# A change to a kernel

A Trainium2 kernel in Tile. Each change is traced through the code before it is run; then its result is given, and at the end why.

## The inputs

From the reference program:

~~~python
D_MODEL = 1024
BATCH = 1
SEQ = 1024
DEPTH = 1
CHUNK = 64
Q_BLOCK = 128
CONV_WIDTH = D_MODEL // 2
CONV_K = 3
DA_HEADS = 4
DA_HEAD_DIM = 64
DA_V_DIM = 2 * DA_HEAD_DIM
DA_QK_WIDTH = 2 * DA_HEADS * DA_HEAD_DIM
DA_V_WIDTH = DA_HEADS * DA_V_DIM
D_FF = 2816
ROPE_THETA = 10000.0
NORM_EPS = 1e-6
LAMBDA_STD = 0.1
IN_SPLITS = [CONV_WIDTH, CONV_WIDTH, CONV_WIDTH, DA_QK_WIDTH, DA_QK_WIDTH, DA_V_WIDTH, D_MODEL, D_MODEL]
IN_WIDTH = sum(IN_SPLITS)
kernel_name = "hybrid_conv_diffattn_macaron_block"
_drawn_inputs = setup_inputs
def setup_inputs(seed: int = 0) -> dict:
    key = jax.random.key(seed)
    ks = jax.random.split(key, 24)
    f32 = jnp.float32
    def w(k, shape, fan_in):
        return jax.random.normal(k, shape, f32) * (fan_in ** -0.5)
    def gain(k, shape):
        return 1.0 + 0.02 * jax.random.normal(k, shape, f32)
    L = DEPTH
    return {
        "x": jax.random.normal(ks[0], (BATCH, SEQ, D_MODEL), f32),
        "norm_ffn1": gain(ks[1], (L, D_MODEL)),
        "ffn1_gate": w(ks[2], (L, D_MODEL, D_FF), D_MODEL),
        "ffn1_up": w(ks[3], (L, D_MODEL, D_FF), D_MODEL),
        "ffn1_down": w(ks[4], (L, D_FF, D_MODEL), D_FF),
        "norm_mix": gain(ks[5], (L, D_MODEL)),
        "w_in": w(ks[6], (L, D_MODEL, IN_WIDTH), D_MODEL),
        "b_gate": 0.01 * jax.random.normal(ks[7], (L, 2 * D_MODEL), f32),
        "conv_w": w(ks[8], (L, CONV_K, CONV_WIDTH), CONV_K),
        "w_conv_out": w(ks[9], (L, CONV_WIDTH, D_MODEL), CONV_WIDTH),
        "lambda_q1": LAMBDA_STD * jax.random.normal(ks[10], (L, DA_HEAD_DIM), f32),
        "lambda_k1": LAMBDA_STD * jax.random.normal(ks[11], (L, DA_HEAD_DIM), f32),
        "lambda_q2": LAMBDA_STD * jax.random.normal(ks[12], (L, DA_HEAD_DIM), f32),
        "lambda_k2": LAMBDA_STD * jax.random.normal(ks[13], (L, DA_HEAD_DIM), f32),
        "subln_g": gain(ks[14], (L, DA_V_DIM)),
        "w_attn_out": w(ks[15], (L, DA_V_WIDTH, D_MODEL), DA_V_WIDTH),
        "w_o": w(ks[16], (L, D_MODEL, D_MODEL), D_MODEL),
        "norm_ffn2": gain(ks[17], (L, D_MODEL)),
        "ffn2_gate": w(ks[18], (L, D_MODEL, D_FF), D_MODEL),
        "ffn2_up": w(ks[19], (L, D_MODEL, D_FF), D_MODEL),
        "ffn2_down": w(ks[20], (L, D_FF, D_MODEL), D_FF),
        "norm_final": gain(ks[21], (D_MODEL,)),
    }
def setup_inputs(seed=0):
    import zlib
    import numpy as np
    out = dict(_drawn_inputs(seed))
    spreads = {}
    factors = {'norm_ffn1': 4.77,
     'b_gate': 26.346,
     'lambda_q1': 200.0,
     'subln_g': 41.768,
     'norm_ffn2': 21.657,
     'norm_final': 20.915,
     'lambda_q2': 43.28,
     'lambda_k2': 8.0}
    for name, (base, spread) in spreads.items():
        noise = np.random.default_rng([zlib.crc32(name.encode()), seed]).standard_normal(out[name].shape)
        drawn = base * np.exp(spread * noise) if base else spread * noise
        out[name] = __import__('jax').numpy.asarray(drawn.astype(out[name].dtype))
    for name, factor in factors.items():
        out[name] = (out[name] * factor).astype(out[name].dtype)
    return out
~~~

## The kernel

This version passes the check below. Parts that the changes do not touch are left out, as marked.

~~~python
import math
from collections import deque
from contextlib import ExitStack
import numpy as np
import concourse.bass as bass
import concourse.tile as tile
from concourse import mybir
from concourse._compat import with_exitstack
from concourse.masks import make_identity
F32 = mybir.dt.float32
F32R = mybir.dt.float32r
AF = mybir.ActivationFunctionType
ALU = mybir.AluOpType
AX = mybir.AxisListType
P = 128
SEQ = 1024
TH = 512
D = 1024
DFF = 2816
NFP = DFF // 256
NWP = 20
EPS = 1e-6
HEADS = 4
LAM_INIT = 0.8 - 0.6 * math.exp(-0.3 * 0)
NEG_BIG = -1.5e38
C_G1, C_GM, C_G2, C_GF = 0, 8, 16, 24
C_BG = 32
C_CW = 48
C_SUB = 60
C_N = 61
ORDER = (2, 1, 7, 6, 4, 5, 3)
A_STEPS = {7: (((0, 0), (0, 0), (1, 0), -1),), 6: (((0, 0), (1, 1), (0, 0), -1),), 5: (((1, 0), (1, 0), (1, 1), 1),)}
A_POST = {6: (((0, 1), (0, 1), (0, 0), -1),)}
A_USE = {1: (0, 0), 2: (0, 1), 3: (0, 1), 4: (1, 1), 5: (1, 0), 6: (0, 0), 7: (0, 0)}
B_STEPS = {7: (((0, 1), (1, 1), (0, 1), -1),), 6: (((0, 0), (0, 1), (0, 0), 1),),
           4: (((1, 0), (1, 0), (0, 0), -1),), 5: (((0, 0), (1, 1), (0, 0), -1),)}
B_USE = {1: (0, 0), 2: (1, 0), 3: (1, 1), 4: (1, 0), 5: (0, 0), 6: (0, 0), 7: (0, 1), 9: (0, 1)}
CHAIN = {2: "z", 1: "x", 7: "w", 6: "x", 4: "w", 5: "x", 3: "x"}
HEADS_OF = (2, 1, 7)
TAKES = {2: (0, 0), 1: (0, 0), 7: (1, 1), 6: (1, 0), 4: (1, 0), 5: (1, 1), 3: (0, 1)}
LAST = {(0, 0): 1, (1, 0): 4, (1, 1): 5, (0, 1): 3}
A_FIRST = {2: (0, 1), 1: (0, 0), 7: (1, 0), 6: (1, 1)}
C_FIRST = {2: (0, 0), 7: (1, 1), 6: (1, 0), 3: (0, 1)}
PLAIN = {(0, 0): 1, (1, 0): 2, (0, 1): 9, (1, 1): 3}
class Operands:
    def __init__(self, k):
        self.k = k
        self.made = {}
        self.left = {}
    def plan(self, i):
        if i in self.left or i in self.made:
            return
        self.left[i] = deque()
        def first():
            self.left[i].extend(self.tiles(i))
        self.left[i].append(None)
        def step():
            l = self.left[i]
            if not l:
                return
            if l[0] is None:
                l.popleft()
                first()
            l.popleft()()
        for _ in range(self.pieces(i)):
            self.k.bg.append(step)
    def get(self, i):
        if i not in self.left and i not in self.made:
            self.plan(i)
        l = self.left[i]
        if l and l[0] is None:
            l.popleft()
            l.extend(self.tiles(i))
        while l:
            l.popleft()()
        return self.made[i]
class Blocks(Operands):
    def __init__(self, k, nk):
        super().__init__(k)
        self.nk = nk
        self.q = [[None, None], [None, None]]
    def pieces(self, i):
        return self.nk
    def tiles(self, i):
        k = self.k
        hi, lo = self.made[i] = (k.t("Q", [P, self.nk, TH], F32R), k.t("Q", [P, self.nk, TH], F32R))
        def one(c):
            for dst, a, b, sign in B_STEPS.get(i, ()):
                d, a, b = (self.q[x][t][:, c, :] for x, t in (dst, a, b))
                k.tt(d, a, b, ALU.add if sign > 0 else ALU.subtract)
            x, t = B_USE[i]
            k.split(self.q[x][t][:, c, :], hi[:, c], lo[:, c], key="b")
        return [lambda c=c: one(c) for c in range(self.nk)]
class Stream(Operands):
    def __init__(self, k, src, chunks):
        super().__init__(k)
        self.src, self.chunks = src, chunks
        self.raw = {}
    def load(self, x):
        i, c = x
        j0, j1 = self.chunks[c]
        r = self.raw[x] = self.k.t("Q", [P, j1 - j0, TH], F32R)
        self.k.nc.sync.dma_start(r.bitcast(F32), self.src[i][:, j0:j1, :])
    def spans(self, x):
        j0, j1 = self.chunks[x[1]]
        return [slice(a, min(a + 2, j1 - j0)) for a in range(0, j1 - j0, 2)]
    def pieces(self, x):
        return len(self.spans(x))
    def tiles(self, x):
        k = self.k
        lo = self.raw.pop(x)
        hi = k.t("Q", list(lo.shape), F32R)
        self.made[x] = hi, lo
        return [lambda s=s: k.split(lo[:, s].bitcast(F32), hi[:, s], lo[:, s], key="b") for s in self.spans(x)]
class K:
    BUFS = {"Q": 19, "A": 4, "F": 4, "C": 10}
    AHEAD = 4
    BG = 4
    HP = 400
    def __init__(self, ctx, tc, io):
        self.tc = tc
        self.nc = tc.nc
        self.io = io
        self.n = 0
        ep = lambda **kw: ctx.enter_context(tc.tile_pool(**kw))
        self.sb = ep(name="sb", bufs=1)
        self.psum = ep(name="psum", bufs=1, space=bass.MemoryType.PSUM)
        self.dram = ep(name="dram", bufs=1, space=bass.MemoryType.DRAM)
        self.acc = {}
        self.queue = deque()
        self.bg = deque()
        self.rot = self.na = 0
        self.halves = deque()
        self.fixed = False
    def t(self, tag, shape, dtype=F32, bufs=None):
        self.n += 1
        return self.sb.tile(shape, dtype, tag=tag, name=f"{tag}_{self.n}", bufs=bufs or self.BUFS.get(tag, 1))
    def C(self, dtype=F32):
        return self.t("C", [P, TH], dtype)
    PS_BUFS = {"ps": 1, "sc": 2, "ot": 1, "at": 2}
    def ps(self, tag="ps"):
        self.n += 1
        w = SEQ if tag == "sc" else TH
        return self.psum.tile([P, w], F32, tag=tag, name=f"{tag}_{self.n}", bufs=self.PS_BUFS[tag])
    def psd(self):
        kind = ("sc", "at", "sc", "ps", "half", "ot", "half", "at")[self.rot % 8]
        self.rot += 1
        if kind == "half":
            return self.halves.popleft()
        r = self.ps(kind)
        if kind == "sc":
            self.halves.append(r[:, TH:])
            return r[:, :TH]
        return r
    def dt(self, name, shape):
        return self.dram.tile(shape, F32, tag=name, name=name)
    def submit(self, prep, run):
        self.queue.append((run, prep()))
        if len(self.queue) > self.AHEAD:
            self.step()
    def step(self):
        run, a = self.queue.popleft()
        run(a)
    def flush(self):
        while self.queue:
            self.step()
        self.rot, self.halves = 0, deque()
    def background(self, n=None):
        for _ in range(min(len(self.bg), n or self.BG)):
            self.bg.popleft()()
    def share(self, key, frac):
        a = self.acc.get(key, 0.0) + frac
        hit = a >= 1.0 - 1e-9
        self.acc[key] = a - 1.0 if hit else a
        return hit
    def tt(self, out, a, b, op, pool=0.0, key="tt"):
        e = self.nc.gpsimd if self.share(key, pool) else self.nc.vector
        e.tensor_tensor(out, a, b, op)
    def split(self, src, hi, lo, hi_act=1.0, lo_pool=0.0, key="s"):
        if self.share(key + "h", hi_act):
            self.nc.scalar.copy(hi, src)
        else:
            self.nc.vector.tensor_copy(hi, src)
        self.tt(lo, src, hi.bitcast(F32), ALU.subtract, lo_pool, key + "l")
    def a_sums(self, steps, get):
        for dst, a, b, sign in steps:
            self.tt(get(*dst), get(*a), get(*b), ALU.add if sign > 0 else ALU.subtract)
    def make_a(self, i, get, nk):
        self.na += 1
        o = self.t("AF"[self.na % 2], [P, 2, nk, P], F32R)
        self.split(get(*A_USE[i]), o[:, 0], o[:, 1], key="a")
        return o
    def mm3(self, ps, a, b, nk, first=True):
        hi, lo = b
        mm = lambda *x, **kw: self.nc.tensor.matmul(*x, skip_group_check=True, **kw)
        for k in range(nk):
            mm(ps, a[:, 0, k], hi[:, k], start=first and k == 0, stop=False)
            mm(ps, a[:, 0, k], lo[:, k], start=False, stop=False)
            mm(ps, a[:, 1, k], hi[:, k], start=False, stop=k == nk - 1)
    def load_raw(self, src):
        r = self.t("Q", [P, 2, 8, P])
        self.nc.sync.dma_start(r, src)
        return r
    def pair_jobs(self, raw, B, done, single=None):
        nc = self.nc
        C, bank = {}, {}
        def job(n, i):
            def prep():
                get = lambda o, k: raw[:, o, 4 * k : 4 * k + 4, :]
                self.a_sums(A_STEPS.get(i, ()), get)
                a = self.make_a(i, get, 4)
                self.a_sums(A_POST.get(i, ()), get)
                return a
            def run(a):
                b = B.get(i)
                if i in HEADS_OF:
                    bank[CHAIN[i]] = self.psd()
                ps = bank[CHAIN[i]]
                self.mm3(ps, a, b, 4, i in HEADS_OF)
                if n + 1 < len(ORDER):
                    B.plan(ORDER[n + 1])
                self.background()
                o, t = TAKES[i]
                if (o, t) not in C and LAST[o, t] == i and single is not None:
                    single(o, t, ps)
                    return
                if (o, t) not in C:
                    C[o, t] = self.C()
                    nc.scalar.copy(C[o, t], ps)
                else:
                    nc.vector.tensor_tensor(C[o, t], C[o, t], ps, ALU.add)
                if LAST[o, t] == i:
                    done(o, t, C[o, t])
            return prep, run
        return [job(n, i) for n, i in enumerate(ORDER)]
    def plain_jobs(self, raws, B, dones):
        made, acc = {}, {}
        def job(x, o, t, n, kk):
            def prep():
                if t == 0:
                    self.na += 1
                    a = made[x, o, kk] = self.t("AF"[self.na % 2], [P, 2, 4, P], F32R)
                    self.split(raws[x][:, o, 4 * kk : 4 * kk + 4, :], a[:, 0], a[:, 1], key="pa")
                return made[x, o, kk]
            def run(a):
                hi, lo = B.get(PLAIN[kk, t])
                if n == 0:
                    acc[x, o, t] = self.psd()
                ps = acc[x, o, t]
                mm = self.nc.tensor.matmul
                for q in range(4):
                    mm(ps, a[:, 0, q], hi[:, q], start=n == q == 0, stop=False)
                    mm(ps, a[:, 0, q], lo[:, q], start=False, stop=False)
                    mm(ps, a[:, 1, q], hi[:, q], start=False, stop=n == 1 and q == 3)
                self.background()
                if n == 1:
                    c = self.C()
                    self.nc.scalar.copy(c, ps)
                    dones[x](o, t, c)
            return prep, run
        return [job(x, o, t, n, kk) for t in range(2) for n, kk in enumerate((t, 1 - t)) for x in range(len(raws)) for o in range(2)]
    def two(self, a, b):
        return [x for ab in zip(a, b) for x in ab]
    def res(self, nks, W, B, key, h, scale, done, ahead=None, pre=None):
        nc = self.nc
        bank = {}
        steps = [(i, c) for i in ORDER for c in range(len(nks))]
        end = len(nks) - 1
        def job(m, i, c, j):
            nk = nks[c]
            get = lambda o, k: W(o, k, c)[:, :nk, j * P : (j + 1) * P]
            both = lambda o, k: W(o, k, c)[:, :nk, j * P : (j + 2) * P]
            def prep():
                if m == 0 and j == 0:
                    B.get(key(i, c))
                if j == 0 and m + 1 < len(steps):
                    B.plan(key(*steps[m + 1]))
                if j % 2 == 0:
                    self.a_sums(A_STEPS.get(i, ()), both)
                a = self.make_a(i, get, nk)
                if j % 2:
                    self.a_sums(A_POST.get(i, ()), lambda o, k: W(o, k, c)[:, :nk, (j - 1) * P : (j + 1) * P])
                return a
            def run(a):
                b = B.get(key(i, c))
                if m == j == 0:
                    self.fixed = True
                if c == 0 and i in HEADS_OF:
                    if CHAIN[i] == "x":
                        if j % 2 == 0:
                            bank["sc"] = self.ps("sc")
                        bank["x", j] = bank["sc"][:, j % 2 * TH : (j % 2 + 1) * TH]
                    else:
                        bank[CHAIN[i], j] = self.ps(("at", "ps", "at", "ot")[j])
                ps = bank[CHAIN[i], j]
                self.mm3(ps, a, b, nk, c == 0 and i in HEADS_OF)
                self.background(2 if i in (2, 1, 7, 6) else None)
                if c < end:
                    return
                o, t = TAKES[i]
                hs = h[o][t][:, j, :]
                nc.vector.scalar_tensor_tensor(hs, ps, scale, hs, ALU.mult, ALU.add)
                if i == 4:
                    done(0, 0, j)
                if LAST[o, t] == i != 1:
                    done(o, t, j)
                if m == len(steps) - 1 and j == 3:
                    self.fixed, self.rot, self.halves = False, 0, deque()
            return prep, run
# ... lines 310 to 318 left out
    def add_square(self, st, t, sq):
        if t not in st:
            st[t] = [sq, 1]
            return
        a = st[t][0]
        if st[t][1] == 1:
            self.nc.vector.scalar_tensor_tensor(a, a, D * EPS / P, sq, ALU.add, ALU.add)
        else:
            self.tt(a, a, sq, ALU.add)
        st[t][1] += 1
    def rstd(self, ps, n, width):
        nc = self.nc
        y = self.C()[:, :width]
        v = self.C()[:, :width]
        nc.scalar.activation(y, ps, AF.Abs_reciprocal_sqrt, scale=1.0 / n)
        nc.vector.scalar_tensor_tensor(v, ps, 0.5 / n, y, ALU.mult, ALU.mult)
        nc.vector.tensor_tensor(v, v, y, ALU.mult)
        nc.vector.scalar_tensor_tensor(v, v, -1.5, y, ALU.add, ALU.mult)
        return v
    def rstd_light(self, ps, n):
        nc = self.nc
        y, v, a = self.C(), self.C(), self.C()
        nc.scalar.activation(y, ps, AF.Abs_reciprocal_sqrt, bias=self.eps, scale=1.0 / n)
        nc.vector.tensor_scalar(v, ps, 0.5 / n, 0.5 * EPS, ALU.mult, ALU.add)
        nc.scalar.activation(a, y, AF.Square)
        nc.gpsimd.tensor_tensor(v, a, v, ALU.mult)
        nc.vector.scalar_tensor_tensor(a, v, -1.5, y, ALU.add, ALU.mult)
        return a
    def setup(self):
        nc = self.nc
        self.cst = self.t("cst", [P, C_N])
        nc.sync.dma_start(self.cst, self.io["consts"])
        self.ones = self.t("ones", [P, P])
        nc.vector.memset(self.ones, 1.0)
        self.eps = self.t("eps", [P, 1])
        nc.vector.memset(self.eps, EPS)
        self.ng = self.t("ng", [P, 32])
        nc.vector.tensor_scalar(self.ng, self.cst[:, 0:32], -1.0, None, ALU.mult)
    def ffn_loads(self, wg, wu):
        return [self.load_raw(wg[0]), self.load_raw(wu[0])]
    def ffn_in(self, raws, B, wg, wu, gd, j0=0):
        nc = self.nc
        for j in range(j0, NFP):
            rg, ru = raws
            G = {}
            def gate_done(o, t, c, G=G):
                G[o, t] = c
                nc.scalar.activation(c, c, AF.Silu)
            def gate_single(o, t, ps, G=G):
                G[o, t] = self.C()
                nc.scalar.activation(G[o, t], ps, AF.Silu)
            def up_done(o, t, c, G=G, j=j):
                self.tt(G[o, t], G[o, t], c, ALU.mult)
                self.finished(G, o, t, gd, j)
            def up_single(o, t, ps, G=G, j=j):
                nc.vector.tensor_tensor(G[o, t], G[o, t], ps, ALU.mult)
                self.finished(G, o, t, gd, j)
# ... lines 376 to 396 left out
    CH = ((0, 3), (3, 7), (7, 11))
    def ffn_out(self, hsrc, gd, wd, done, pre=None):
        nc = self.nc
        h = done.h = [[None, None], [None, None]]
        B = Stream(self, gd, self.CH)
        W = {}
        def ahead(i, c):
            B.load((i, c))
            if i in A_FIRST:
                o, kk = A_FIRST[i]
                j0, j1 = self.CH[c]
                W[o, kk, c] = self.t("Q", [P, j1 - j0, TH])
                nc.sync.dma_start(W[o, kk, c], wd[kk, o, :, j0:j1, :])
            if i in C_FIRST and c == 1:
                o, t = C_FIRST[i]
                h[o][t] = self.t("Q", [P, 4, TH])
                nc.sync.dma_start(h[o][t], hsrc[o][t])
        self.res([b - a for a, b in self.CH], lambda *x: W[x], B, lambda i, c: (i, c), h, 0.5, done, ahead, pre)
    def load_h(self, src):
        h = [[None, None], [None, None]]
        for t in range(2):
            for o in range(2):
                h[o][t] = self.t("Q", [P, 4, TH])
                self.nc.sync.dma_start(h[o][t], src[o][t])
        return h
class Finish:
    def __init__(self, k, gcol, spill):
        self.k, self.gcol, self.spill = k, gcol, spill
        self.h = None
        self.st, self.cnt = {}, {0: 0, 1: 0}
        self.B = Blocks(k, 4)
# ... lines 428 to 446 left out
    def scale(self, t):
        k = self.k
        ps = k.ps() if k.fixed else k.psd()
        with k.tc.high_priority(offset=k.HP):
            k.nc.tensor.matmul(ps, k.ones, self.st[t][0], start=True, stop=True)
            self.r = k.rstd(ps, D, TH)
    def apply(self, t, a, b):
        u = self.B.q[a][t][:, b, :]
        with self.k.tc.high_priority(offset=self.k.HP):
            self.k.tt(u, u, self.r, ALU.mult)
    def after(self, t):
        for i in (1, 2) if t == 0 else (3, 9, 7):
            self.B.plan(i)
class Start:
# ... lines 461 to 464 left out
        raws = [k.t("Q", [P, 2, 8, P]) for _ in range(2)]
        self.st, self.r, self.s, self.A, self.acc, self.G = {}, {}, {}, {}, {}, {}
        self.B = Blocks(k, 4)
        self.B.q = self.h
# ... lines 469 to 483 left out
        self.raws = raws
    WARM = 20
    def gain(self, o, j, neg=False):
        c = C_G1 + 4 * o + j
        return (self.k.ng if neg else self.k.cst)[:, c : c + 1]
    def operand(self, o, t, js):
        nc = self.k.nc
        hi, lo = self.s[o, t]
        for j in js:
            src = self.h[o][t][:, j]
            nc.scalar.activation(hi[:, j], src, AF.Copy, scale=self.gain(o, j))
            nc.vector.scalar_tensor_tensor(lo[:, j], src, self.gain(o, j), hi[:, j].bitcast(F32), ALU.mult, ALU.subtract)
    def squares(self, o, t):
        k, nc = self.k, self.k.nc
        for j in range(4):
            sq = k.C()
            nc.scalar.activation(sq, self.h[o][t][:, j], AF.Square)
            k.add_square(self.st, t, sq)
    def norm(self, t):
        k, nc = self.k, self.k.nc
        ps = self.sc[1][:, :TH] if t == 0 else k.ps("at")
        nc.tensor.matmul(ps, k.ones, self.st[t][0], start=True, stop=True)
        self.r[t] = k.rstd(ps, D, TH)
    def apply(self, t, o):
        for j in range(4):
            u = self.h[o][t][:, j]
            self.k.nc.vector.scalar_tensor_tensor(u, u, self.gain(o, j, True), self.r[t], ALU.mult, ALU.mult)
    def weights(self, x, o, kk):
        k = self.k
        k.na += 1
        a = self.A[x, o, kk] = k.t("AF"[k.na % 2], [P, 2, 4, P], F32R)
        k.split(self.raws[x][:, o, 4 * kk : 4 * kk + 4, :], a[:, 0], a[:, 1], key="pa")
    def mm(self, x, o, t, kk):
        k = self.k
        if kk == 0:
            if t == 1 and x == 0:
                self.acc[x, o] = self.sc[1 - o][:, TH:]
            else:
                self.acc[x, o] = k.ps({(0, 1, 0): "ps", (0, 1, 1): "ot", (1, 1, 1): "ps"}.get((t, x, o), "at"))
        ps, a, (hi, lo) = self.acc[x, o], self.A[x, o, kk], self.s[kk, t]
        for q in range(4):
            for n, (y, z) in enumerate(((0, hi), (0, lo), (1, hi))):
                k.nc.tensor.matmul(ps, a[:, y, q], z[:, q], start=kk == q == n == 0, stop=kk == 1 and q == 3 and n == 2)
    def ev(self, x, o, t):
        k, nc = self.k, self.k.nc
        c = k.C()
        nc.vector.scalar_tensor_tensor(c, self.acc.pop((x, o)), -1.0, self.r[t], ALU.mult, ALU.mult)
        if x == 0:
            nc.scalar.activation(c, c, AF.Silu)
            self.G[o, t] = c
        else:
            g = self.G[o, t]
            k.tt(g, g, c, ALU.mult)
            k.finished(self.G, o, t, self.gd, 0)
    def run(self, load):
        k = self.k
        XO = [(0, 0), (0, 1), (1, 0), (1, 1)]
        B = self.B.get
        self.sc = [k.ps("sc"), k.ps("sc")]
        for _ in range(self.WARM):
            k.nc.tensor.matmul(self.sc[0][:, :P], k.ones, k.ones, start=True, stop=True)
        self.operand(0, 0, (0, 1))
        self.weights(0, 0, 0)
        self.operand(0, 0, (2, 3))
        self.mm(0, 0, 0, 0)
        for x, o in XO[1:]:
            self.weights(x, o, 0)
            self.mm(x, o, 0, 0)
        self.squares(0, 0)
        self.operand(1, 0, range(4))
        for o in range(2):
            self.weights(0, o, 1)
        self.mm(0, 0, 0, 1)
        self.squares(1, 0)
        for o in range(2):
            self.weights(1, o, 1)
        self.operand(0, 1, range(4))
        self.squares(0, 1)
        self.norm(0)
        self.mm(0, 1, 0, 1)
        self.operand(1, 1, range(4))
        self.squares(1, 1)
        raws = load()
        self.mm(1, 0, 0, 1)
        self.ev(0, 0, 0)
        self.ev(0, 1, 0)
        self.mm(1, 1, 0, 1)
        self.ev(1, 0, 0)
        self.ev(1, 1, 0)
        for x, o in XO[:2]:
            self.mm(x, o, 1, 0)
        self.apply(0, 0)
        self.norm(1)
        for x, o in XO[2:]:
            self.mm(x, o, 1, 0)
        B(1)
        self.apply(0, 1)
        self.mm(*XO[0], 1, 1)
        B(2)
        for x, o in XO[1:]:
            self.mm(x, o, 1, 1)
        self.apply(1, 1)
        for x, o in XO:
            self.ev(x, o, 1)
        self.apply(1, 0)
        self.B.plan(7)
        return raws
class FinishMix(Finish):
    def __init__(self, k, gcol, spill):
        super().__init__(k, gcol, spill)
        self.ud = {x: k.dt(f"ud{x[0]}{x[1]}", [P, 4, TH]) for x in ((0, 1),)}
    def apply(self, t, a, b):
        super().apply(t, a, b)
        if (a, t) in self.ud:
            self.k.nc.sync.dma_start(self.ud[a, t][:, b, :], self.B.q[a][t][:, b, :])
class FinishOut(Finish):
    def apply(self, t, a, b):
        super().apply(t, a, b)
        self.k.nc.sync.dma_start(self.k.io["out"][a, t, :, b, :], self.B.q[a][t][:, b, :])
    def after(self, t):
        pass
class Mixer:
    def __init__(self, k):
        self.k = k
        d = k.dt
        self.qk = {(w, p): d(f"qk{w}{p}", [4, 64, SEQ]) for w in "qk" for p in range(2)}
        self.vd = [d(f"vd{h}", [P, SEQ]) for h in range(HEADS)]
        self.yd = [[d(f"yd{a}{t}", [P, 2, TH]) for t in range(2)] for a in range(2)]
        self.od = [[d(f"od{a}{t}", [P, 2, TH]) for t in range(2)] for a in range(2)]
        self.gd = [[d(f"gd{w}{j}", [P, 4, TH]) for j in range(4)] for w in range(2)]
        self.zd = [d(f"zd{j}", [P, SEQ]) for j in range(4)]
    def constants(self):
        k, nc = self.k, self.k.nc
        self.ident = k.t("ident", [P, P])
        make_identity(nc, self.ident)
        mm = k.C()
        nc.gpsimd.memset(mm[:, 0:192], 0.0)
        nc.gpsimd.memset(mm[0:1, 0:64], 1.0)
        nc.gpsimd.memset(mm[0:1, 128:192], NEG_BIG)
        self.mask = k.t("msk", [P, 192], F32R)
        nc.vector.tensor_copy(self.mask, mm[:, 0:192])
        lam = k.C()
        lv = k.C()[:, 0:256]
        nc.sync.dma_start(lv, k.io["lambdas"])
        nc.vector.tensor_tensor(lam[:, 0:64], lv[:, 0:64], lv[:, 64:128], ALU.mult)
        nc.vector.tensor_tensor(lam[:, 64:128], lv[:, 128:192], lv[:, 192:256], ALU.mult)
        ls = k.t("lams", [P, 4])
        nc.vector.tensor_reduce(ls[:, 0:2], lam[:, 0:128].rearrange("p (a b) -> p a b", b=64), AX.X, ALU.add)
        nc.scalar.activation(ls[:, 2:4], ls[:, 0:2], AF.Exp)
        self.nlam = k.t("nlam", [P, 1])
        nc.vector.tensor_tensor(self.nlam, ls[:, 3:4], ls[:, 2:3], ALU.subtract)
        nc.vector.tensor_scalar(self.nlam, self.nlam, LAM_INIT, None, ALU.subtract)
        self.gsub = k.t("gsub", [P, 1])
        nc.vector.tensor_scalar(self.gsub, k.cst[:, C_SUB : C_SUB + 1], -(1.0 - LAM_INIT), None, ALU.mult)
    def rope_done(self, which, p):
        k, nc = self.k, self.k.nc
        X = {}
        def done(o, t, c):
            X[o, t] = c
            if (1 - o, t) not in X:
                return
            x1, x2 = X[0, t], X[1, t]
            cos, sin = self.cs[:, 0, t * TH : (t + 1) * TH], self.cs[:, 1, t * TH : (t + 1) * TH]
            b, d = k.C(), k.C()
            tt = k.tt
            tt(b, x2, sin, ALU.mult)
            tt(d, x1, sin, ALU.mult)
            tt(x1, x1, cos, ALU.mult)
            tt(x2, x2, cos, ALU.mult)
            tt(x1, x1, b, ALU.subtract)
            tt(x2, x2, d, ALU.add)
            dst = self.qk[which, p]
            for hh, x in ((0, x1), (1, x2)):
                for c4 in range(4):
                    nc.sync.dma_start(dst[c4, 32 * hh : 32 * hh + 32, t * TH : (t + 1) * TH], x[32 * c4 : 32 * c4 + 32, :])
        return done
    def v_done(self, p):
        def done(o, t, c):
            self.k.nc.sync.dma_start(self.vd[2 * p + o][:, t * TH : (t + 1) * TH], c)
        return done
    def conv_done(self, j):
        k, nc = self.k, self.k.nc
        X, Z = {}, {}
        def done(o, t, c):
            X[o, t] = c
            if (1 - o, t) not in X:
                return
            z = Z[t] = k.t("C", [P, TH + 2])
            k.tt(z[:, 2:], X[1, t], X[0, t], ALU.mult)
            if len(Z) < 2:
                return
            nc.gpsimd.memset(Z[0][:, 0:2], 0.0)
            nc.vector.tensor_copy(Z[1][:, 0:2], Z[0][:, TH:])
            w = lambda a: k.cst[:, C_CW + 3 * j + a : C_CW + 3 * j + a + 1]
            for th in range(2):
                zc, z = X[0, th], Z[th]
                nc.scalar.mul(zc, z[:, 2:], w(2))
                nc.vector.scalar_tensor_tensor(zc, z[:, 1 : TH + 1], w(1), zc, ALU.mult, ALU.add)
                nc.vector.scalar_tensor_tensor(zc, z[:, 0:TH], w(0), zc, ALU.mult, ALU.add)
                nc.sync.dma_start(self.zd[j][:, th * TH : (th + 1) * TH], zc)
        return done
    def bg_done(self, jp):
        k, nc = self.k, self.k.nc
        def done(o, t, c):
            zc = k.C()
            nc.sync.dma_start(zc, self.zd[2 * jp + o][:, t * TH : (t + 1) * TH])
            k.tt(c, c, zc, ALU.mult)
            nc.sync.dma_start(self.yd[jp][t][:, o, :], c)
        return done
    def gate_bias(self, w, j, o):
        c = C_BG + 8 * w + j + 4 * o
        return self.k.cst[:, c : c + 1]
    def gate_done(self, w, j):
        k, nc = self.k, self.k.nc
        def done(o, t, c):
            if w == 0:
                nc.scalar.activation(c, c, AF.Sigmoid, bias=self.gate_bias(w, j, o))
            nc.sync.dma_start(self.gd[w][j][:, 2 * o + t, :], c)
        return done
    PAIRS = ([("g", 0, j) for j in range(4)]
             + [("k", 0), ("q", 0), ("v", 0), ("k", 1), ("q", 1), ("v", 1)]
             + [("c", 0), ("c", 1), ("b", 0), ("c", 2), ("c", 3), ("b", 1)]
             + [("g", 1, j) for j in range(4)])
    def loads(self):
        k = self.k
        r = [k.load_raw(k.io["w_in"][0]), k.load_raw(k.io["w_in"][1])]
        self.cs = k.t("Q", [P, 2, SEQ])
        k.nc.sync.dma_start(self.cs, k.io["rope"])
        return r
    def done(self, idx):
        pr = self.PAIRS[idx]
        return {"k": lambda: self.rope_done("k", pr[1]), "q": lambda: self.rope_done("q", pr[1]),
                "v": lambda: self.v_done(pr[1]), "c": lambda: self.conv_done(pr[1]),
                "b": lambda: self.bg_done(pr[1]), "g": lambda: self.gate_done(pr[1], pr[2])}[pr[0]]()
    def head(self, h):
        k, nc = self.k, self.k.nc
        p, c0 = h // 2, 2 * (h % 2)
        kst = k.t("Q", [P, 2, SEQ], F32R)
        v = k.t("Q", [P, 2, 8, P], F32R)
        self.kv[h] = (kst, v)
        for s in range(2):
            kds = []
            for a in range(2):
                kd = k.C()
                for r in range(2):
                    nc.sync.dma_start(kd[64 * r : 64 * r + 64, :], self.qk["k", p][c0 + s][:, a * TH : (a + 1) * TH])
                kds.append(kd)
            yield
            for a, kd in enumerate(kds):
                ks = kst[:, s, a * TH : (a + 1) * TH]
                nc.scalar.copy(ks, kd)
                nc.gpsimd.tensor_tensor(ks[64:128], kd[64:128], ks[64:128].bitcast(F32), ALU.subtract)
                yield
        vraws = []
        for a in range(2):
            vraws.append(k.C())
            nc.sync.dma_start(vraws[a], self.vd[h][:, a * TH : (a + 1) * TH])
        yield
        for a, vraw in enumerate(vraws):
            tp = k.ps("at")
            for b in range(4):
                nc.tensor.transpose(tp[:, b * P : (b + 1) * P], vraw[:, b * P : (b + 1) * P], self.ident)
            src = tp.rearrange("p (b n) -> p b n", n=P)
            k.split(src, v[:, 0, 4 * a : 4 * a + 4], v[:, 1, 4 * a : 4 * a + 4], 1.0, 0.0, "v")
            yield
    def load_q(self, h, qp):
        k, nc = self.k, self.k.nc
        p, c0 = h // 2, 2 * (h % 2)
        qraw = k.t("C", [P, 2, 256])
        for r in range(2):
            nc.sync.dma_start(qraw[64 * r : 64 * r + 64], self.qk["q", p][c0 : c0 + 2, :, qp * 256 : (qp + 1) * 256].rearrange("s f n -> f s n"))
        qs = self.qs[h, qp] = k.t("A", [P, 2, 2, 256], F32R)
        yield
        nc.scalar.copy(qs[:, 0], qraw)
        nc.gpsimd.tensor_tensor(qs[:, 1], qraw, qs[:, 0].bitcast(F32), ALU.subtract)
    def score(self, h, qp, qb, s):
        k, nc = self.k, self.k.nc
        qs, kst = self.qs[h, qp], self.kv[h][0]
        n = (2 * qp + qb + 1) * P
        sc = k.ps("sc")
        for a in range(0, n, TH):
            w = min(TH, n - a)
            for hl in range(2):
                nc.tensor.matmul(sc[:, a : a + w], qs[:, hl, s, qb * P : (qb + 1) * P], kst[:, s, a : a + w],
                                 start=hl == 0, stop=hl == 1 and a + w < n)
        nc.tensor.matmul(sc[:, n - 64 : n], self.mask[:, 0:128], self.mask[:, 128:192], start=False, stop=True)
        self.sc[h, qp, qb, s] = sc[:, :n]
    def peak(self, h, qp, qb, s):
        k, nc = self.k, self.k.nc
        sc = self.sc[h, qp, qb, s]
        if s == 0:
            self.e[h, qp, qb] = k.t("Q", [P, 2, SEQ]), k.t("sm", [P, 8], bufs=4)
        sm = self.e[h, qp, qb][1]
        nc.vector.tensor_reduce(sm[:, s : s + 1], sc, AX.X, ALU.max)
    def expo(self, h, qp, qb, s):
        k, nc = self.k, self.k.nc
        sc = self.sc.pop((h, qp, qb, s))
        e, sm = self.e[h, qp, qb]
        nc.scalar.mul(sm[:, 2 + s : 3 + s], sm[:, s : s + 1], -0.125)
        nc.scalar.activation(e[:, s, : sc.shape[1]], sc, AF.Exp, bias=sm[:, 2 + s : 3 + s], scale=0.125, accum_out=sm[:, 4 + s : 5 + s])
    def scaled(self, h, qp, qb):
        k, nc = self.k, self.k.nc
        e, sm = self.e[h, qp, qb]
        n = (2 * qp + qb + 1) * P
        nc.vector.reciprocal(sm[:, 6:7], sm[:, 4:5])
        nc.gpsimd.tensor_scalar(e[:, 0, :n], e[:, 0, :n], sm[:, 6:7], 1.0, ALU.mult, ALU.mult)
    def combine(self, h, qp, qb):
        k, nc = self.k, self.k.nc
        e, sm = self.e[h, qp, qb]
        n = (2 * qp + qb + 1) * P
        nc.vector.reciprocal(sm[:, 7:8], sm[:, 5:6])
        nc.vector.tensor_tensor(sm[:, 7:8], sm[:, 7:8], self.nlam, ALU.mult)
        nc.vector.scalar_tensor_tensor(e[:, 0, :n], e[:, 1, :n], sm[:, 7:8], e[:, 0, :n], ALU.mult, ALU.add)
    def turn(self, h, qp, i):
        k, nc = self.k, self.k.nc
        if i > qp:
            return
        tp = k.ps("at").rearrange("p (b q n) -> p b q n", b=2, q=2)
        for b in range(2):
            for qb in range(2):
                if not (i == qp and b == 1 and qb == 0):
                    e = self.e[h, qp, qb][0]
                    nc.tensor.transpose(tp[:, b, qb], e[:, 0, (2 * i + b) * P : (2 * i + b + 1) * P], self.ident)
        self.tp[h, qp, i] = tp
    def turned(self, h, qp, i):
        k = self.k
        if i > qp:
            return
        tp = self.tp.pop((h, qp, i))
        at = self.at[h, qp, i] = k.t("A", [P, 2, 2, 2, P], F32R)
        if i == qp:
            for b in range(2):
                k.split(tp[:, b, b:], at[:, 0, b, b:], at[:, 1, b, b:], 1.0, 0.0, "at")
            for qb in range(2):
                self.e.pop((h, qp, qb))
        else:
            k.split(tp, at[:, 0], at[:, 1], 1.0, 0.0, "at")
    def av(self, h, qp, i):
        k, nc = self.k, self.k.nc
        if i > qp:
            return
        at = self.at.pop((h, qp, i))
        v = self.kv[h][1]
        if i == 0:
            self.ot[h, qp] = k.ps("ot")[:, :256]
        ot = self.ot[h, qp]
        for b in range(2):
            f = 1 if i == qp and b == 1 else 0
            for m, (x, y) in enumerate(((0, 0), (0, 1), (1, 0))):
                nc.tensor.matmul(ot[:, f * P :], v[:, x, 2 * i + b], at[:, y, b, f:].rearrange("p q n -> p (q n)"),
                                 start=i == 0 and b == 0 and m == 0, stop=i == qp and b == 1 and m == 2)
    def result(self, h, qp):
        k, nc = self.k, self.k.nc
        osb = k.C()[:, :256]
        nc.scalar.activation(osb, self.ot.pop((h, qp)), AF.Copy)
        q0 = (qp % 2) * 256
        nc.sync.dma_start(self.od[h // 2][qp // 2][:, h % 2, q0 : q0 + 256], osb)
    def settle(self):
        if self.ready is not None:
            self.ready()
            self.ready = None
    def attend(self, fill, late):
        self.tp, self.at, self.ot = {}, {}, {}
        units = [(h, qp) for h in range(HEADS) for qp in (range(4) if h % 2 == 0 else range(3, -1, -1))]
        for i, _ in enumerate(self.head(0)):
            if i in self.FIRST:
                fill()
        for _ in self.load_q(*units[0]):
            pass
        empty = iter(())
        nxt = empty
        last = None
        for n in range(len(units) + 2):
            u = units[n] if n < len(units) else None
            p = units[n - 1] if 0 < n <= len(units) else None
            on = lambda f, x, *a: f(*x, *a) if x is not None else None
            ql = self.load_q(*units[n + 1]) if n + 1 < len(units) else empty
            if n % 4 == 1 and n // 4 + 1 < HEADS:
                nxt = self.head(n // 4 + 1)
            next(nxt, None)
            if n >= 13:
                next(late, None)
            next(ql, None)
            on(self.score, u, 0, 0)
            self.settle()
            fill()
            on(self.peak, u, 0, 0)
            on(self.expo, u, 0, 0)
# ... lines 872 to 880 left out
            on(self.scaled, u, 0)
            fill()
            next(nxt, None)
            if n >= 13:
                next(late, None)
            on(self.score, u, 1, 0)
            self.settle()
# ... lines 888 to 916 left out
    def plain(self, idxs, f):
        k, nc = self.k, self.k.nc
        H = {(0, 0): f.B.get(1), (1, 0): f.B.get(2), (1, 1): f.B.get(3)}
# ... lines 920 to 928 left out
        def weights(i, o):
            if i not in raw:
                raw[i] = k.load_raw(k.io["w_in"][i])
            r = []
            for kk in range(2):
                a = k.t("F", [P, 2, 4, P], F32R)
                k.split(raw[i][:, o, 4 * kk : 4 * kk + 4, :], a[:, 0], a[:, 1], 1.0, 0.5, "pw")
                r.append(a)
            return r
# ... lines 938 to 953 left out
                            def ready(ps=ps, o=o, t=t, w=w, j=j):
                                g = k.C()
                                nc.scalar.copy(g, ps)
                                nc.sync.dma_start(self.gd[w][j][:, 2 * o + t, :], g)
# ... lines 958 to 965 left out
    def split_y(self, src):
        k = self.k
        r = k.t("Q", [P, 2, 2, TH], F32R)
        for j in range(2):
            k.split(src[:, j], r[:, 0, j], r[:, 1, j], 0.7, 0.4, "y")
        return r
    def merge(self, w, yq, wsrc, m):
        k, nc = self.k, self.k.nc
        def weights(n, j, o):
            raw = k.t("C", [P, 4, P])
            nc.sync.dma_start(raw, wsrc[j][:, o])
            a = k.t("FA"[n % 2] if w == 1 else "F", [P, 2, 4, P], F32R)
            k.split(raw, a[:, 0], a[:, 1], 1.0, 0.5 if w == 0 else 0.0, "ma")
            return a
        def gates(j, o, t):
            g = k.C()
            nc.sync.dma_start(g, self.gd[w][j][:, 2 * o + t, :])
            if w == 1:
                nc.scalar.activation(g, g, AF.Sigmoid, bias=self.gate_bias(w, j, o))
            return g
# ... lines 986 to 988 left out
        else:
            seq = [(x, t) for t in (1, 0) for x in todo]
        ws = {x: weights(n, *x) for n, x in enumerate(todo[:2])}
        for n, ((j, o), t) in enumerate(seq):
            g = gates(j, o, t)
            a = ws[j, o]
            self.settle()
            ps = k.psd() if self.dense else k.ps()
            c = 0
            for kk in range(4):
# ... lines 999 to 1001 left out
                for x, y in ((0, 0), (0, 1), (1, 0)):
                    nc.tensor.matmul(ps, a[:, x, kk], b[:, y, kk % 2], start=c == 0, stop=c == 11)
                    c += 1
            if len(ws) < 8 and (w == 1 or n % 4 > 1):
                ws[todo[len(ws)]] = weights(len(ws), *todo[len(ws)])
            ms = m[o][t][:, j]
            if w == 0:
                def ready(ms=ms, ps=ps, g=g):
                    nc.scalar.copy(ms, ps)
                    nc.gpsimd.tensor_tensor(ms, ms, g, ALU.mult)
                self.ready = ready
                if self.dense:
                    self.settle()
            else:
                nc.vector.tensor_tensor(g, ps, g, ALU.mult)
                k.tt(ms, ms, g, ALU.add)
            yield
    NPLAIN = 4
    FIRST = (4, 5, 6, 7)
    def run(self, raws, f, load_h, done, pre):
        k, nc, io = self.k, self.k.nc, self.k.io
        B = f.B
        self.kv, self.qs, self.e, self.sc = {}, {}, {}, {}
        self.ready, self.dense = None, False
        raws = list(raws)
        ns = NWP - self.NPLAIN
        def project(jobs):
            for n, (p, r) in enumerate(jobs):
                if n == 2 and len(raws) < ns:
                    raws.append(k.load_raw(io["w_in"][len(raws)]))
                k.submit(p, r)
        project(k.plain_jobs(raws[:2], B, [self.done(0), self.done(1)]))
        for idx in range(2, ns):
            project(k.pair_jobs(raws[idx], B, self.done(idx)))
        k.flush()
        ET = mybir.EngineType
        with k.tc.manual_schedule(engines={ET.PE, ET.DVE, ET.Activation, ET.Pool}):
            m = [[k.t("Q", [P, 4, TH]) for t in range(2)] for a_ in range(2)]
            yq = [[None, None], [None, None]]
            def values():
                for t in range(2):
                    for a in range(2):
                        yq[a][t] = k.t("Q", [P, 2, 2, TH], F32R)
                        y = [k.C(), k.C()]
                        for j in range(2):
                            nc.sync.dma_start(y[j], self.yd[a][t][:, j])
                        yield
                        for j in range(2):
                            k.split(y[j], yq[a][t][:, 0, j], yq[a][t][:, 1, j], 1.0, 1.0, "y")
            oq = [[None, None], [None, None]]
            def normed():
                Y = {}
# ... lines 1054 to 1057 left out
                for t in (1, 0):
# ... lines 1059 to 1061 left out
                    for i in range(4):
                        sq = k.C()
                        nc.scalar.activation(sq, Y[t][:, i], AF.Square)
                        pss.append(k.psd())
                        nc.tensor.matmul(pss[i], k.ones, sq, start=True, stop=True)
                        yield
# ... lines 1068 to 1073 left out
            def filling():
                yield from self.plain(range(ns, NWP), f)
                for _ in late:
                    pass
                yield from self.merge(0, yq, io["w_conv_out"], m)
            late = values()
            fill = filling()
            next(fill)
            self.attend(lambda: next(fill, None), late)
# ... lines 1083 to 1085 left out
        for _ in normed():
            next(fill, None)
            next(fill, None)
        for _ in fill:
            pass
        for _ in self.merge(1, oq, io["w_attn_out"], m):
            pass
        W = {}
# ... lines 1094 to 1096 left out
        done.h = load_h()
# ... lines 1098 to 1101 left out
def block_kernel(ctx, tc, io):
# ... lines 1103 to 1108 left out
    raws = {}
    k.setup()
    ET = mybir.EngineType
# ... lines 1112 to 1127 left out
def _pairs(w, cols):
    kt = w.shape[0] // P
    a = w.reshape(kt, P, -1, P)[:, :, cols]
    a = a.reshape(kt, P, len(cols) // 2, 2, P)
    return np.ascontiguousarray(a.transpose(2, 1, 3, 0, 4))
def _quads(w):
    kt = w.shape[0] // P
    a = w.reshape(2, kt // 2, P, 2, TH)
    return np.ascontiguousarray(a.transpose(0, 3, 2, 1, 4))
def _cols(v):
    return v.reshape(-1, P).T
def _rope():
    p = (10000.0 ** (np.arange(0, 64, 2) / 64.0)).astype(np.float32)
    inv = np.float32(1.0) / p
    ang = (np.arange(SEQ, dtype=np.float32)[:, None] * inv[None, :]).astype(np.float64)
    cos, sin = np.cos(ang).astype(np.float32), np.sin(ang).astype(np.float32)
    return np.stack([np.tile(cos.T, (4, 1)), np.tile(sin.T, (4, 1))], axis=1)
def _w_in(w):
    c = {"xc": 0, "bg": 512, "cg": 1024, "q": 1536, "k": 2048, "v": 2560, "gc": 3072, "ga": 4096}
    tiles = []
# ... lines 1148 to 1160 left out
def kernel(**inputs):
# ... lines 1162 to 1166 left out
    def down(w):
        return _quads(w.reshape(NFP, 2, P, D).transpose(1, 0, 2, 3).reshape(DFF, D))
# ... lines 1169 to 1191 left out
    io = {n: nc.dram_tensor(f"in_{n}", a.shape, F32, kind="ExternalInput").ap() for n, a in arrays.items()}
    io["out"] = nc.dram_tensor("out_0", (2, 2, P, 4, TH), F32, kind="ExternalOutput").ap()
# ... lines 1194 to 1200 left out
~~~

## The check

Each version is built for the chip and then run in the instruction-level simulator with its race detector on. The run must end, and the outputs must be finite and agree with the reference within bounds. A version can fail by a data race, a semaphore race, a deadlock, NaN or inf, wrong values, a read of memory that it has not written, or a refusal by the build. The simulator fills memory that was never written with NaN and refuses most reads of bytes that still belong to an earlier tile. Tile gives a tile its slot at its first write; tiles of one tag take their slots in the order in which the code first writes them, while other ready work may be reordered; a deadlock over slots is found when the kernel is built. The race detector takes semaphore waits and drains, with what follows from them, as order. Queue order serves between TensorE's matmuls and transposes, except in the row-tile case below; on another engine it does not order a compute instruction's write after an earlier compute instruction's read, whatever the distance. It also counts as data races, when nothing orders them, two engines on one PSUM bank and 32-partition quadrant, reads included; two matmuls from different row tiles of one tiling mode into one bank and quadrant; and two Pool instructions in which different Q7 cores both read or both write the same 16 partitions, the cores being counted from each operand's start partition. A wait on an engine's compute instruction covers its earlier compute instructions. Most reads of SBUF or PSUM bytes last written under another tensor's name are refused, padding included.

## Change 1, to the kernel above

~~~diff
--- before.py
+++ after.py
@@ -129,6 +129,7 @@
         self.acc = {}
         self.queue = deque()
         self.bg = deque()
+        self.slow = deque()
         self.rot = self.na = 0
         self.halves = deque()
         self.fixed = False
@@ -165,6 +166,9 @@
         while self.queue:
             self.step()
         self.rot, self.halves = 0, deque()
+    def aside(self, n=None):
+        for _ in range(min(len(self.slow), n or (2 if len(self.slow) > 3 else 1))):
+            self.slow.popleft()()
     def background(self, n=None):
         for _ in range(min(len(self.bg), n or self.BG)):
             self.bg.popleft()()
@@ -231,6 +235,7 @@
                     nc.vector.tensor_tensor(C[o, t], C[o, t], ps, ALU.add)
                 if LAST[o, t] == i:
                     done(o, t, C[o, t])
+                self.aside()
             return prep, run
         return [job(n, i) for n, i in enumerate(ORDER)]
     def plain_jobs(self, raws, B, dones):
@@ -611,7 +616,7 @@
         self.yd = [[d(f"yd{a}{t}", [P, 2, TH]) for t in range(2)] for a in range(2)]
         self.od = [[d(f"od{a}{t}", [P, 2, TH]) for t in range(2)] for a in range(2)]
         self.gd = [[d(f"gd{w}{j}", [P, 4, TH]) for j in range(4)] for w in range(2)]
-        self.zd = [d(f"zd{j}", [P, SEQ]) for j in range(4)]
+        self.bd = [[d(f"bd{a}{t}", [P, 2, TH]) for t in range(2)] for a in range(2)]
     def constants(self):
         k, nc = self.k, self.k.nc
         self.ident = k.t("ident", [P, P])
@@ -646,16 +651,19 @@
             cos, sin = self.cs[:, 0, t * TH : (t + 1) * TH], self.cs[:, 1, t * TH : (t + 1) * TH]
             b, d = k.C(), k.C()
             tt = k.tt
-            tt(b, x2, sin, ALU.mult)
-            tt(d, x1, sin, ALU.mult)
-            tt(x1, x1, cos, ALU.mult)
-            tt(x2, x2, cos, ALU.mult)
-            tt(x1, x1, b, ALU.subtract)
-            tt(x2, x2, d, ALU.add)
             dst = self.qk[which, p]
-            for hh, x in ((0, x1), (1, x2)):
-                for c4 in range(4):
-                    nc.sync.dma_start(dst[c4, 32 * hh : 32 * hh + 32, t * TH : (t + 1) * TH], x[32 * c4 : 32 * c4 + 32, :])
+            def products():
+                tt(b, x2, sin, ALU.mult)
+                tt(d, x1, sin, ALU.mult)
+                tt(x1, x1, cos, ALU.mult)
+            def sums():
+                tt(x2, x2, cos, ALU.mult)
+                tt(x1, x1, b, ALU.subtract)
+                tt(x2, x2, d, ALU.add)
+                for hh, x in ((0, x1), (1, x2)):
+                    for c4 in range(4):
+                        nc.sync.dma_start(dst[c4, 32 * hh : 32 * hh + 32, t * TH : (t + 1) * TH], x[32 * c4 : 32 * c4 + 32, :])
+            k.slow.extend((products, sums))
         return done
     def v_done(self, p):
         def done(o, t, c):
@@ -675,20 +683,22 @@
             nc.gpsimd.memset(Z[0][:, 0:2], 0.0)
             nc.vector.tensor_copy(Z[1][:, 0:2], Z[0][:, TH:])
             w = lambda a: k.cst[:, C_CW + 3 * j + a : C_CW + 3 * j + a + 1]
-            for th in range(2):
-                zc, z = X[0, th], Z[th]
+            def half(th):
+                zc, z, b = X[0, th], Z[th], k.C()
+                nc.sync.dma_start(b, self.bd[j // 2][th][:, j % 2])
                 nc.scalar.mul(zc, z[:, 2:], w(2))
                 nc.vector.scalar_tensor_tensor(zc, z[:, 1 : TH + 1], w(1), zc, ALU.mult, ALU.add)
                 nc.vector.scalar_tensor_tensor(zc, z[:, 0:TH], w(0), zc, ALU.mult, ALU.add)
-                nc.sync.dma_start(self.zd[j][:, th * TH : (th + 1) * TH], zc)
+                def gated():
+                    k.tt(zc, zc, b, ALU.mult)
+                    nc.sync.dma_start(self.yd[j // 2][th][:, j % 2], zc)
+                k.slow.appendleft(gated)
+            k.slow.extend((lambda: half(0), lambda: half(1)))
         return done
     def bg_done(self, jp):
         k, nc = self.k, self.k.nc
         def done(o, t, c):
-            zc = k.C()
-            nc.sync.dma_start(zc, self.zd[2 * jp + o][:, t * TH : (t + 1) * TH])
-            k.tt(c, c, zc, ALU.mult)
-            nc.sync.dma_start(self.yd[jp][t][:, o, :], c)
+            nc.sync.dma_start(self.bd[jp][t][:, o, :], c)
         return done
     def gate_bias(self, w, j, o):
         c = C_BG + 8 * w + j + 4 * o
@@ -701,15 +711,12 @@
             nc.sync.dma_start(self.gd[w][j][:, 2 * o + t, :], c)
         return done
     PAIRS = ([("g", 0, j) for j in range(4)]
-             + [("k", 0), ("q", 0), ("v", 0), ("k", 1), ("q", 1), ("v", 1)]
-             + [("c", 0), ("c", 1), ("b", 0), ("c", 2), ("c", 3), ("b", 1)]
+             + [("b", 0), ("k", 0), ("b", 1), ("q", 0), ("c", 0), ("v", 0)]
+             + [("c", 1), ("k", 1), ("c", 2), ("q", 1), ("c", 3), ("v", 1)]
              + [("g", 1, j) for j in range(4)])
     def loads(self):
         k = self.k
-        r = [k.load_raw(k.io["w_in"][0]), k.load_raw(k.io["w_in"][1])]
-        self.cs = k.t("Q", [P, 2, SEQ])
-        k.nc.sync.dma_start(self.cs, k.io["rope"])
-        return r
+        return [k.load_raw(k.io["w_in"][0]), k.load_raw(k.io["w_in"][1])]
     def done(self, idx):
         pr = self.PAIRS[idx]
         return {"k": lambda: self.rope_done("k", pr[1]), "q": lambda: self.rope_done("q", pr[1]),
@@ -740,7 +747,7 @@
             nc.sync.dma_start(vraws[a], self.vd[h][:, a * TH : (a + 1) * TH])
         yield
         for a, vraw in enumerate(vraws):
-            tp = k.ps("at")
+            tp = k.ps("at") if h else k.psd()
             for b in range(4):
                 nc.tensor.transpose(tp[:, b * P : (b + 1) * P], vraw[:, b * P : (b + 1) * P], self.ident)
             src = tp.rearrange("p (b n) -> p b n", n=P)
@@ -845,9 +852,8 @@
     def attend(self, fill, late):
         self.tp, self.at, self.ot = {}, {}, {}
         units = [(h, qp) for h in range(HEADS) for qp in (range(4) if h % 2 == 0 else range(3, -1, -1))]
-        for i, _ in enumerate(self.head(0)):
-            if i in self.FIRST:
-                fill()
+        for _ in self.first:
+            fill()
         for _ in self.load_q(*units[0]):
             pass
         empty = iter(())
@@ -1017,7 +1023,6 @@
                 k.tt(ms, ms, g, ALU.add)
             yield
     NPLAIN = 4
-    FIRST = (4, 5, 6, 7)
     def run(self, raws, f, load_h, done, pre):
         k, nc, io = self.k, self.k.nc, self.k.io
         B = f.B
@@ -1027,15 +1032,25 @@
         ns = NWP - self.NPLAIN
         def project(jobs):
             for n, (p, r) in enumerate(jobs):
-                if n == 2 and len(raws) < ns:
+                if n in (2, 4) and len(raws) < ns:
                     raws.append(k.load_raw(io["w_in"][len(raws)]))
                 k.submit(p, r)
         project(k.plain_jobs(raws[:2], B, [self.done(0), self.done(1)]))
-        for idx in range(2, ns):
-            project(k.pair_jobs(raws[idx], B, self.done(idx)))
-        k.flush()
+        doubles = lambda idx: project(k.two(*(k.pair_jobs(raws[i], B, self.done(i)) for i in (idx, idx + 1))))
+        doubles(2)
         ET = mybir.EngineType
         with k.tc.manual_schedule(engines={ET.PE, ET.DVE, ET.Activation, ET.Pool}):
+            self.first = self.head(0)
+            for idx in range(4, ns, 2):
+                if idx == 4:
+                    self.cs = k.t("Q", [P, 2, SEQ])
+                    nc.sync.dma_start(self.cs, io["rope"])
+                if idx == ns - 2:
+                    k.slow.extend([lambda: next(self.first, None)] * 9)
+                doubles(idx)
+            k.flush()
+            while k.slow:
+                k.aside()
             m = [[k.t("Q", [P, 4, TH]) for t in range(2)] for a_ in range(2)]
             yq = [[None, None], [None, None]]
             def values():
~~~

### Trace

1. Hunks, in order.
   - `K.slow` is a new deque, and `aside` pops one closure, or two when more than three wait.
   - `pair_jobs.run` ends with `self.aside()`.
   - DRAM tiles `zd` become `bd[a][t]`, [P,2,TH].
   - `rope_done` defers its six DVE operations and the stores into `products` and `sums` (tag C).
   - `conv_done` defers `half(0)`, `half(1)`, each of which pushes `gated` (C tiles, `bd`, `yd`); `bg_done` only stores.
   - `PAIRS` is reordered, and `cs` (tag Q) moves out of `loads`.
   - `head(0)` takes `psd()` banks. `attend` drains `self.first`.
   - `project` loads at n = 2 and 4, `doubles` interleaves two pairs, and most pairs now lie inside `manual_schedule`.

2. Producers of the new DRAM names. `bg_done(jp)` writes `self.bd[jp][t][:, o, :]`; `half` reads `self.bd[j // 2][th][:, j % 2]`. The old code paired `zd[2 * jp + o]` with `yd[jp][t][:, o]`, so j = 2·jp + o, and the indices agree. The new indices are b0 = 4, b1 = 6, c0 = 8, c1 = 10, c2 = 12, c3 = 14, so every `bd` part is written before its read. `gated` writes `yd[j // 2][th][:, j % 2]`, which `values` reads after `while k.slow: k.aside()`.

3. Does `head(0)` read finished data? It needs `qk["k",0]` (pair 5) and `vd[0]` (pair 9), and the first `load_q` needs `qk["q",0]` (pair 7). The head closures enter only at `idx == ns - 2`, which is 14. The last four jobs of pairs 12 and 13 are still queued then, but these are c2 and q1, which the head does not read. Closed by `if idx == ns - 2`.

4. Raw tiles. The first two come from `loads`; `plain_jobs` adds 2 and 3; `doubles(2)` adds 4 and 5; and so on until `doubles(12)` adds 14 and 15. `raws[i]` always exists when `pair_jobs` is built. The order in which `_w_in` packs columns is left out; whether it follows `PAIRS` cannot be read.

5. Q slots (19), in code order, during `doubles(2)`. Operands 1, 2, 3, 7 take 8, the four `q` blocks 4, raws 2 to 5 another 4: 16. Operand 9 is used by the last four plain jobs, which run on the first four submits, so it is gone.
   - Operand 6 is planned at run 4: 18 at most, then block (0,1) is free, leaving 17.
   - Operand 4 at run 6: 19, then block (1,0) is free, 18.
   - Operand 5 at run 8 would seem to give 20. However, job 12's prep precedes run 8, and it is raw 2's last reader, so 17 + 2 = 19.

   It fits with none spare, because `cs` is not yet written.

6. Q slots later. At `idx == 4` the 14 operand tiles, raws 4 and 5 and `cs` make 17; with raws 6 and 7, 19. Each new load at n = 2 follows the preps that end the two older raws. In `doubles(14)` nothing is loaded: 14 + `cs` + raws 14, 15 = 17, then `kst` 18 and `v` 19. It fits exactly.

7. C slots (10) on a middle double, (c, k). Runs go c2, k2, c1, k1, c7, k7, c6, k6, c4, k4, c5, k5, c3, k3. Six sums are live after k6. At c4 `z0` replaces X[1,0] (7 at the write); at k4 `products` first writes `b` and `d` (8). `sums` at c5 frees four, leaving four. At c3 come C[0,1], `z1` and `half(0)`'s `b`; k3 sees `gated`, `half(1)`, `products`, `sums` queued and runs two. The total stays at 8 or below.

8. C slots at the heads. After q4, `slow` holds `sums` and nine heads.
   - c5 runs `sums` and head 1 (two `kd`): 6. q5 runs heads 2 and 3, freeing both.
   - c3 adds C[0,1] and `z1`, then heads 4 and 5.
   - q3 adds its C[0,1] (8), runs head 6, then head 7 writes two `vraw` after the `kd` go: 8.
   - The next pair's i = 2 adds one: 9. Heads 8 and 9 then free the `vraw`.
   - The following run adds one and `half(0)`'s `b`: 9 again, and `gated` frees three tiles.

   Nine of ten is the peak, so no C cycle forms.

9. Nine nexts against the generator: per s, one yield after the loads and two after the splits (6), one after `vraws`, two after the transposes: 9. All writes are traced by the ninth, and `for _ in self.first: fill()` only ends it. Four early fills vanish. Work shifts later in `attend` and `normed`, whose lines are partly left out; `for _ in fill` still drains it. Slot pressure there cannot be totalled.

10. PSUM. A double takes six banks: z, z, x, x, w, w. A full rotation is eight, but a new `sc` also needs the half handed out four calls before. Offsets 4 and 5 meet only the z banks, already copied by `nc.scalar.copy(C[o, t], ps)`. With heads 8 and 9 the sequence is z, tp, tp, z, x, x, w, w: offsets 4 to 7 meet z, tp, tp, z, all evacuated. Each accumulation group has its own bank. The Trainium skill's PSUM page says `first_mm` clears the whole bank × quadrants; transposes starting in the tp bank disturb no open group.

11. Operand legality and order. `tp.rearrange` is applied to a contiguous one-bank slice. Pool touches only SBUF: the `memset` on `Z[0]` and the subtraction at `ks[64:128]`. Could a reused C slot race between the Pool reads of `kd` and a later write? Each new tile's first write waits for the old tile's release, which covers all its accessors. `z[:, 0:TH]` reads columns 0 and 1 from the `memset` or the `tensor_copy`, both traced before `half` is queued. DVE read-after-write pairs split across closures keep tracked dependencies.

12. Closure binding: `half(th)` receives its index as an argument, `gated` binds that call's `zc`, `b`, `th`, and `products` and `sums` bind one call's tiles. `appendleft` puts `gated` ahead of the other half, and the pop count is fixed before the loop. `self.cs` is set before the first rope closure.

13. Weighing. No printed line yields a race or stale read. The riskiest new access is `gated`'s product with `b`, closed by the DMA from `bd` placed after both b pairs. The tightest resource is tag Q at 19 of 19, closed by raw 2's last prep and by the late `cs`. What remains is the hidden packing order in `_w_in` and the slot load late in `attend`. The forecast is a pass, with a slot deadlock or wrong values as the lesser possibilities.

Verdict before the run: it passes the check (chance of passing: 75 in 100).

### Result

The version passed the check.

## Why change 1 passed

A near version deadlocked:

~~~text
DeadlockException: Deadlock detected!
Tile Q_783_6629 (needed by I-6630, InstDMACopy from kernel.py::206) is waiting for a slot of tag 'Q' of pool 'sb' (bufs=19); all of that tag's slots are held by Q_535_4472, Q_536_4473, Q_538_4494, Q_539_4495, Q_591_4941, Q_592_4942, Q_596_4988, Q_597_4989, Q_626_5280, Q_627_5281, Q_632_5329, Q_633_5330, Q_638_5378, Q_639_5379, Q_641_5415, Q_740_6294, Q_747_6336, Q_772_6578, Q_776_6586.
If the tiles on a line above must be live at the same time, raise bufs= for their tag or give some of them another tag.
  line 1208, in kernel: with tile.TileContext(nc, schedule_with_timeline_sim=True) as tc:
~~~

From that version to this one:

~~~diff
--- before.py
+++ after.py
@@ -167,6 +167,6 @@
             self.step()
         self.rot, self.halves = 0, deque()
-    def aside(self, n=1):
-        for _ in range(min(len(self.slow), n)):
+    def aside(self, n=None):
+        for _ in range(min(len(self.slow), n or (2 if len(self.slow) > 3 else 1))):
             self.slow.popleft()()
     def background(self, n=None):
@@ -712,6 +712,6 @@
         return done
     PAIRS = ([("g", 0, j) for j in range(4)]
-             + [("b", 0), ("k", 0), ("v", 0), ("q", 0), ("b", 1), ("k", 1), ("v", 1), ("q", 1)]
-             + [("c", j) for j in range(4)]
+             + [("b", 0), ("k", 0), ("b", 1), ("q", 0), ("c", 0), ("v", 0)]
+             + [("c", 1), ("k", 1), ("c", 2), ("q", 1), ("c", 3), ("v", 1)]
              + [("g", 1, j) for j in range(4)])
     def loads(self):
@@ -1046,9 +1046,10 @@
                     self.cs = k.t("Q", [P, 2, SEQ])
                     nc.sync.dma_start(self.cs, io["rope"])
-                if idx == ns - 4:
+                if idx == ns - 2:
                     k.slow.extend([lambda: next(self.first, None)] * 9)
                 doubles(idx)
             k.flush()
-            k.aside(100)
+            while k.slow:
+                k.aside()
             m = [[k.t("Q", [P, 4, TH]) for t in range(2)] for a_ in range(2)]
             yq = [[None, None], [None, None]]
~~~

The easiest place to break was tag `Q`, `"Q": 19`. `head(0)` adds two tiles of it, `kst` and `v`. The version starts it at `if idx == ns - 2`, where `len(raws) < ns` no longer holds and nothing is loaded: 14 operand tiles, `cs`, raws 14 and 15, `kst` and `v` make exactly 19.

The near version started it at `ns - 4`, so raws 14 and 15 were loaded beside it. Name distances in its message match that reading: `Q_740` and `Q_747` are raws 12 and 13, `Q_772` is `kst`, `Q_776` raw 14, and the waiting `Q_783` is raw 15. With 14 operands and `Q_641` (`cs`) the holders number 19, so raw 15 needs a twentieth.

Raws 12 and 13 are last read by the preps at n = 12 and 13. At one closure per run, `v` is first written at about n = 8, before those preps and after raw 15 in tag order. The message prints no cycle. Likely `v` waits behind raw 15, the scalar engine's later prep copies wait behind `v` under `manual_schedule`, and raw 15 waits on those preps. The 19 slots come from the code and the slot message; that tiles of one tag are first written in code order is stated under the check.

That version's `k.aside(100)` fixes its count before `half` pushes `gated`, so closures could be left undone; this is not run. `while k.slow` drains them.

On a chip. No chip run of this version is shown, and a pass in the simulator leaves that open.

The trace in hindsight. The forecast was right. Step 6 decided it: "In `doubles(14)` nothing is loaded" and the sum 19 are correct, and they are what the near version broke. Step 3 closed `if idx == ns - 2` only as a question of finished data; the same line also holds the slot count.

Step 8 is false at "q3 adds its C[0,1] (8)": with one `kd` already freed by head 5 the count there is 7. Its later 8 and its peaks of 9 recount correctly. Its "`gated` frees three tiles" is also off: `gated` is the last reader of two, `zc` and `b`, while `z0` is already free after `half(0)`; the peak does not change.

Steps 4 and 9 left the packing in `_w_in` and the hidden lines of `attend` and `normed` open; the pass settles both for this run.

To carry over. When a generator's tile allocations are moved into an earlier loop trip, recount the tag's slots with every prefetch still issued in that trip, and see whether the freeing reads come after the new tile's first write in code order.
